# A change to a kernel

A Trainium2 kernel in Tile for eight cores. Each change is traced through the code before it is run; then its result is given, and at the end why.

## The inputs

From the reference program:

~~~python
D_MODEL = 2048
BATCH = 1
SEQ = 256
DEPTH = 1
CHUNK = 64
Q_BLOCK = 128
CONV_WIDTH = D_MODEL // 2
ATTN_WIDTH = D_MODEL - CONV_WIDTH
CONV_KERNEL = 31
N_HEADS = 8
V_HEAD_DIM = ATTN_WIDTH // N_HEADS
QK_HEAD_DIM = V_HEAD_DIM // 2
D_FF = 5632
N_MOD = 9
IN_WIDTH = 2 * CONV_WIDTH + 3 * ATTN_WIDTH
EPS = 1e-6
NEG_INF = -1e30
kernel_name = 'hybrid_conformer_diffattn_macaron_block'
_drawn_inputs = setup_float32
def setup_float32(seed: int = 0) -> dict:
    key = jax.random.key(0)
    ks = jax.random.split(key, 26)
    f32 = jnp.float32
    D, L = D_MODEL, DEPTH
    def nrm(k, shape, std):
        return jax.random.normal(k, shape, f32) * std
    return {
        'x': nrm(ks[0], (BATCH, SEQ, D), 1.0),
        'c': nrm(ks[1], (BATCH, D), 1.0),
        'w_ada': nrm(ks[2], (L, D, N_MOD * D), 0.5 * D ** -0.5),
        'b_ada': nrm(ks[3], (L, N_MOD * D), 0.01),
        'g_pre': 1.0 + nrm(ks[4], (L, 3, D), 0.02),
        'g_post': 1.0 + nrm(ks[5], (L, 3, D), 0.02),
        'w_ffn1_gate': nrm(ks[6], (L, D, D_FF), D ** -0.5),
        'w_ffn1_up': nrm(ks[7], (L, D, D_FF), D ** -0.5),
        'w_ffn1_down': nrm(ks[8], (L, D_FF, D), D_FF ** -0.5),
        'w_in': nrm(ks[9], (L, D, IN_WIDTH), D ** -0.5),
        'b_in_conv': nrm(ks[10], (L, 2 * CONV_WIDTH), 0.02),
        'w_dw': nrm(ks[11], (L, CONV_KERNEL, CONV_WIDTH), CONV_KERNEL ** -0.5),
        'b_dw': nrm(ks[12], (L, CONV_WIDTH), 0.02),
        'conv_ln_g': 1.0 + nrm(ks[13], (L, CONV_WIDTH), 0.02),
        'conv_ln_b': nrm(ks[14], (L, CONV_WIDTH), 0.02),
        'lam_q1': nrm(ks[15], (L, QK_HEAD_DIM), 0.1),
        'lam_k1': nrm(ks[16], (L, QK_HEAD_DIM), 0.1),
        'lam_q2': nrm(ks[17], (L, QK_HEAD_DIM), 0.1),
        'lam_k2': nrm(ks[18], (L, QK_HEAD_DIM), 0.1),
        'subln_g': 1.0 + nrm(ks[19], (L, V_HEAD_DIM), 0.02),
        'w_out': nrm(ks[20], (L, CONV_WIDTH + ATTN_WIDTH, D), (CONV_WIDTH + ATTN_WIDTH) ** -0.5),
        'w_ffn2_gate': nrm(ks[21], (L, D, D_FF), D ** -0.5),
        'w_ffn2_up': nrm(ks[22], (L, D, D_FF), D ** -0.5),
        'w_ffn2_down': nrm(ks[23], (L, D_FF, D), D_FF ** -0.5),
    }
def setup_float32(seed=0):
    import zlib
    import numpy as np
    out = dict(_drawn_inputs(seed))
    spreads = {}
    factors = {'b_ada': 3.969,
     'g_pre': 6.218,
     'g_post': 7.78,
     'b_in_conv': 22.445,
     'b_dw': 8.0,
     'conv_ln_g': 36.788,
     'conv_ln_b': 37.711,
     'lam_q1': 4.996,
     'lam_k1': 6.773,
     'lam_q2': 5.318,
     'lam_k2': 8.0,
     'subln_g': 34.344}
    for name, (base, spread) in spreads.items():
        noise = np.random.default_rng([zlib.crc32(name.encode()), seed]).standard_normal(out[name].shape)
        drawn = base * np.exp(spread * noise) if base else spread * noise
        out[name] = __import__('jax').numpy.asarray(drawn.astype(out[name].dtype))
    for name, factor in factors.items():
        out[name] = (out[name] * factor).astype(out[name].dtype)
    return out
def setup_inputs():
    return {k: jnp.asarray(v).astype(jnp.bfloat16) for k, v in setup_float32(0).items()}
~~~

## The kernel

This version passes the check below.

~~~python
import numpy as np
import concourse.bass as bass
import concourse.tile as tile
from concourse import mybir
from concourse.masks import make_identity
BF = mybir.dt.bfloat16
F16 = mybir.dt.float16
F32 = mybir.dt.float32
I32 = mybir.dt.int32
AF = mybir.ActivationFunctionType
ALU = mybir.AluOpType
AX = mybir.AxisListType
GROUPS = [list(range(8))]
ALL8 = ("core_a", "core_b", "hbm")
D = 2048
KT = 16
SEQ = 256
FF = 704
EPS = 1e-6
NEG = -1e30
NH = 2
TG = SEQ // NH
TO = TG // 8
LAM_INIT = 0.8 - 0.6
LEAD = 6
def input_shard_spec():
    return {
        "c": (None, ALL8),
        "w_ada": (None, ALL8, None),
        "w_ffn1_gate": (None, None, ALL8),
        "w_ffn1_up": (None, None, ALL8),
        "w_ffn1_down": (None, ALL8, None),
        "w_ffn2_gate": (None, None, ALL8),
        "w_ffn2_up": (None, None, ALL8),
        "w_ffn2_down": (None, ALL8, None),
        "w_dw": (None, None, ALL8),
        "b_dw": (None, ALL8),
        "conv_ln_g": (None, ALL8),
        "conv_ln_b": (None, ALL8),
    }
def kernel(tc: tile.TileContext, ins: dict, outs: list) -> None:
    import contextlib
    nc = tc.nc
    pid = nc.partition_id()
    ET = mybir.EngineType
    with contextlib.ExitStack() as es:
        es.enter_context(nc.allow_low_precision("bf16 operands"))
        es.enter_context(nc.allow_non_contiguous_dma(reason="small vectors"))
        es.enter_context(tc.manual_schedule(engines={ET.PE, ET.Activation, ET.DVE, ET.Pool, ET.SP}))
        _body(tc, nc, es, pid, ins, outs[0])
def _body(tc, nc, es, pid, ins, out):
    cp = es.enter_context(tc.sbuf_pool(name="const", bufs=1))
    wgu = es.enter_context(tc.sbuf_pool(name="wgu", bufs=16))
    wdp = es.enter_context(tc.sbuf_pool(name="wdp", bufs=5))
    wap = es.enter_context(tc.sbuf_pool(name="wap", bufs=3))
    wk = es.enter_context(tc.sbuf_pool(name="work", bufs=1))
    wk2 = es.enter_context(tc.sbuf_pool(name="work2", bufs=2))
    pmm = es.enter_context(tc.psum_pool(name="pmm", bufs=6))
    pst = es.enter_context(tc.psum_pool(name="pst", bufs=2))
    def mmps():
        return pmm.tile([128, 512], F32, name="mm")
    def stps():
        return pst.tile([128, 512], F32, name="st")
    def trps(dt=BF):
        return pst.tile([128, 1024], dt, name="tr", tag="st")
    INFLIGHT = [3200]
    loads = []
    def sync_dep(a, b, why):
        tc.add_manual_dep(a.ins, b.ins.name,
                          mybir.DependencyInfo(mybir.DependencyClass.Sync, mybir.DependencyReason.DATA), reason=why)
    def load(dst, src, n, after=None):
        i = nc.sync.dma_start(out=dst, in_=src)
        t = n * 3.03
        for p, d in reversed(loads):
            t += d
            if t > INFLIGHT[0]:
                sync_dep(i, p, "bounded DMA queue")
                break
        if after is not None:
            sync_dep(i, after, "exchange first")
        loads.append((i, n * 3.03))
    ada_w = {}
    def load_ada(i):
        t = wap.tile([128, 2, D], BF, name="ada")
        for j in range(2):
            for q in range(2):
                load(t[:, j, q * 1024:(q + 1) * 1024],
                     ins["w_ada"][0, j * 128:(j + 1) * 128, i * D + q * 1024:i * D + (q + 1) * 1024], 262)
        ada_w[i] = t
    def load_gu(l):
        res = []
        for kt in range(KT):
            t = wgu.tile([128, 2, FF], BF, name="gu")
            for a, n in enumerate(("gate", "up")):
                load(t[:, a, :], ins[f"w_ffn{l}_{n}"][0, kt * 128:(kt + 1) * 128, :], 180, pend0[2] if l == 1 and kt == 0 else None)
            res.append(t)
            if l == 1 and kt == 0:
                load_x(1)
        return res
    wd_tail = cp.tile([128, D], BF, name="wd_tail")
    def load_d(l):
        res = [wdp.tile([128, D], BF, name="wd") for _ in range(5)] + [wd_tail]
        for q in range(2):
            for i in range(6):
                n = 128 if i < 5 else 64
                load(res[i][0:n, q * 1024:(q + 1) * 1024], ins[f"w_ffn{l}_down"][0, i * 128:i * 128 + n, q * 1024:(q + 1) * 1024], 2 * n)
        return res
    stc = cp.tile([2, 128], BF, name="stc")
    nc.sync.dma_start(out=stc[:], in_=ins["c"][0].rearrange("(j p) -> j p", p=128))
    load_ada(1)
    load_ada(0)
    xs = []
    xt = cp.tile([128, 2, D], BF, name="xt", tag="xt")
    def load_x(i, after=None):
        t = xt[:, i, :]
        for q in range(2):
            load(t[:, q * 1024:(q + 1) * 1024], ins["x"][0, i * 128:(i + 1) * 128, q * 1024:(q + 1) * 1024], 262, after)
        xs.append(t)
    load_x(0)
    nc.scalar.preload_act_table_set("natural_log_exp_and_others")
    stA = cp.tile([96, 128], BF, name="stA")
    nc.scalar.dma_start(out=stA[0:48, :], in_=ins["g_pre"][0].rearrange("l (k p) -> (l k) p", p=128))
    nc.scalar.dma_start(out=stA[48:96, :], in_=ins["g_post"][0].rearrange("l (k p) -> (l k) p", p=128))
    stB = cp.tile([128, 128], BF, name="stB")
    nc.scalar.dma_start(out=stB[:], in_=ins["b_ada"][0, 0:16384].rearrange("(k p) -> k p", p=128))
    stC = cp.tile([16, 128], BF, name="stC")
    nc.scalar.dma_start(out=stC[:], in_=ins["b_ada"][0, 16384:18432].rearrange("(k p) -> k p", p=128))
    ident = cp.tile([128, 128], BF, name="ident")
    make_identity(nc, ident[:])
    ones_d = cp.tile([128, 128], BF, name="ones_d")
    nc.vector.memset(ones_d[:], 1.0 / D)
    ones_v = cp.tile([128, 128], BF, name="ones_v")
    nc.vector.memset(ones_v[:], 1.0 / 128.0)
    ones_f = cp.tile([128, 128], F32, name="ones_f")
    nc.vector.memset(ones_f[:], 1.0)
    ones_c = cp.tile([128, 1], F32, name="ones_c")
    nc.vector.memset(ones_c[:], 1.0 / 1024.0)
    nc.vector.memset(wd_tail[64:128, :], 0.0)
    sg = cp.tile([128, 6, TG], F32, name="sg")
    nc.vector.memset(sg[64:128, 5, :], 0.0)
    at = []
    for g in range(NH):
        t = cp.tile([128, 6, TG], BF, name=f"at{g}")
        nc.vector.memset(t[64:128, 5, :], 0.0)
        at.append(t)
    epsv = cp.tile([128, 1], F32, name="epsv")
    nc.vector.memset(epsv[:], EPS)
    def rstd_of(ms, n, name, scale=1.0):
        y = wk2.tile([128, n], F32, name=f"ny_{name}")
        nc.scalar.activation(y[:], ms, AF.Ln, bias=epsv[:, 0:1], scale=scale)
        nc.scalar.activation(y[:], y[:], AF.Exp, scale=-0.5)
        return y
    def sigmoid_in(dst, src, bias=0.0):
        nc.vector.tensor_scalar(dst, src, bias, -44.0, ALU.add, ALU.max)
    def sigmoid_out(dst):
        nc.scalar.activation(dst, dst, AF.Exp, scale=-1.0)
        nc.scalar.activation(dst, dst, AF.Ln, bias=1.0)
        nc.scalar.activation(dst, dst, AF.Exp, scale=-1.0)
    def sigmoid(dst, src, bias=0.0):
        sigmoid_in(dst, src, bias)
        sigmoid_out(dst)
    ps = trps()
    nc.tensor.transpose(ps[:, 0:2], stc[:, :], ident[0:2, 0:2])
    cT = cp.tile([128, 2, 2], BF, name="cT")
    cth = cp.tile([128, 2], F32, name="cth")
    sigmoid(cth[:], ps[:, 0:2])
    nc.vector.tensor_mul(cth[:], cth[:], ps[:, 0:2])
    nc.vector.tensor_copy(cT[:, :, 0], cth[:])
    nc.vector.tensor_sub(cT[:, :, 1], cth[:], cT[:, :, 0])
    NV = 37
    stD = cp.tile([NV, 128], BF, name="stD")
    table = np.zeros((8, 128, TO + 1), np.float32)
    for r in range(8):
        table[r, r * TO:(r + 1) * TO, 0:TO] = np.eye(TO)
        table[r, :, TO] = -(2.0 ** -(r + 1.0))
    table_d = nc.inline_tensor(table.reshape(8 * 128, TO + 1), name="per_core")
    tablet = cp.tile([128, TO + 1], F32, name="tablet")
    nc.scalar.dma_start(out=tablet[:], in_=table_d[bass.ds(pid * 128, 128), :])
    nslope = tablet[:, TO:TO + 1]
    nc.scalar.dma_start(out=stD[0:31, :], in_=ins["w_dw"][0])
    nc.scalar.dma_start(out=stD[31:32, :], in_=ins["b_dw"][:, :])
    nc.scalar.dma_start(out=stD[32:33, :], in_=ins["conv_ln_g"][:, :])
    nc.scalar.dma_start(out=stD[33:34, :], in_=ins["conv_ln_b"][:, :])
    nc.scalar.dma_start(out=stD[34:35, :], in_=ins["subln_g"][:, :])
    nc.scalar.dma_start(out=stD[35:37, :], in_=ins["b_in_conv"][0].rearrange("(a c) -> a c", a=2)[:, bass.ds(pid * 128, 128)])
    gpp = cp.tile([128, 96], F32, name="gpp")
    bada = cp.tile([128, 144], F32, name="bada")
    ps = trps()
    nc.tensor.transpose(ps[:, 0:96], stA[:, :], ident[0:96, 0:96])
    nc.vector.tensor_copy(gpp[:], ps[:, 0:96])
    ps = trps()
    nc.tensor.transpose(ps[:, 0:128], stB[:, :], ident[:, :])
    nc.tensor.transpose(ps[:, 128:144], stC[:, :], ident[0:16, 0:16])
    nc.vector.tensor_copy(bada[:], ps[:, 0:144])
    mod, ada_rec = {}, {}
    class Stage:
        def __init__(self, name, outs, n):
            self.cm = tc.collective(replica_groups=GROUPS, shared_outs=outs, sems=n, stream=name)
            self.cc = self.cm.__enter__()
            self.free = list(self.cc.sems)
        def send(self, dst, src, **kw):
            sem = self.free.pop(0)
            inc = self.cc.remote_dma_broadcast_einops(dst, src, remote_sem=sem, **kw)
            self.cc.wait_inc(sem, inc, acquire=[dst])
            return self.cc.last_trigger
        def close(self):
            assert not self.free
            self.cm.__exit__(None, None, None)
    def ada_buf(ids):
        return cp.tile([128, 8, len(ids) * 16], F32, name=f"adar{ids[0]}")
    def rr_bufs():
        return [wk.tile([128, 2, 8, 8 * TO], BF, name=f"rr{g}") for g in range(NH)]
    def ada_send(st, ids, rec):
        n = len(ids)
        part = cp.tile([128, n * 16], F32, name=f"adap{ids[0]}")
        ps = stps()
        for a, i in enumerate(ids):
            w = ada_w[i]
            for m in range(16):
                for j in range(2):
                    nc.tensor.matmul(ps[:, (a * 16 + m) * 2:(a * 16 + m) * 2 + 2], lhsT=w[:, j, m * 128:(m + 1) * 128],
                                     rhs=cT[:, j, :], start=j == 0, stop=j == 1)
        red = nc.vector.tensor_reduce(part[:], ps[:, 0:n * 32].rearrange("p (f u) -> p f u", u=2), AX.X, ALU.add)
        st.send(rec[:], part[:], repeat="R p f -> S p R f")
        return ids, rec, red
    def ada_recv(pending):
        ids, rec, _ = pending
        n = len(ids)
        res = cp.tile([128, n * 16], F32, name=f"adas{ids[0]}")
        nc.vector.tensor_reduce(res[:], rec[:].rearrange("p r f -> p f r"), AX.X, ALU.add)
        for a, i in enumerate(ids):
            m = cp.tile([128, 16], F32, name=f"mod{i}")
            nc.vector.tensor_add(m[:], res[:, a * 16:(a + 1) * 16], bada[:, i * 16:(i + 1) * 16])
            mod[i] = m
    def scale_vec(i, l):
        t = cp.tile([128, 16], F32, name=f"A{l}")
        nc.vector.scalar_tensor_tensor(t[:], mod[i][:], 1.0, gpp[:, l * 16:(l + 1) * 16], ALU.add, ALU.mult)
        return t
    def gate_vec(i, l, f):
        t = cp.tile([128, 16], F32, name=f"G{l}")
        nc.vector.scalar_tensor_tensor(t[:], mod[i][:], f, gpp[:, 48 + l * 16:48 + (l + 1) * 16], ALU.mult, ALU.mult)
        return t
    h1 = cp.tile([128, KT, SEQ], F16, name="h1", tag="h1")
    def x_stats(i):
        junk = wk.tile([128, D], BF, name="junk", tag=f"rr{i}")
        ss = wk2.tile([128, 1], F32, name="ss")
        nc.scalar.activation(junk[:], xs[i], AF.Square, accum_out=ss[:])
        return rstd_of(ss[:], 1, "x", scale=1.0 / D)
    def x_diag(r):
        dg = wk2.tile([128, 128], F16, name="dg")
        nc.vector.tensor_scalar(dg[:], ident[:], r[:, 0:1], None, ALU.mult)
        return dg
    def x_mod(i, dg, q):
        ps = mmps() if i or q < 3 else stps()
        for k in range(4):
            kt = q * 4 + k
            nc.tensor.matmul(ps[:, k * 128:(k + 1) * 128], lhsT=xs[i][:, kt * 128:(kt + 1) * 128], rhs=dg[:], start=True, stop=True)
        yield
        for k in range(4):
            kt = q * 4 + k
            dst = h1[:, kt, i * 128:(i + 1) * 128]
            if (q % 2 if i else q == 3):
                nc.scalar.activation(dst, ps[:, k * 128:(k + 1) * 128], AF.Identity, bias=S1[:, kt:kt + 1], scale=A1[:, kt:kt + 1])
            else:
                nc.vector.tensor_scalar(dst, ps[:, k * 128:(k + 1) * 128], A1[:, kt:kt + 1], S1[:, kt:kt + 1], ALU.mult, ALU.add)
        yield
    rec = ada_buf([1, 0])
    st = Stage("s0", [rec[:]], 1)
    pend0 = ada_send(st, [1, 0], rec)
    st.close()
    dg0 = x_diag(x_stats(0))
    xm = [x_mod(0, dg0, q) for q in range(4)]
    for q in range(4):
        next(xm[q])
    wg1 = load_gu(1)
    r1 = x_stats(1)
    ada_recv(pend0)
    A1 = scale_vec(1, 0)
    S1 = mod[0]
    for q in range(4):
        next(xm[q])
    dg1 = x_diag(r1)
    load_ada(2)
    wd1 = load_d(1)
    load_ada(4)
    load_ada(3)
    def gu_tiles():
        return [mmps() for _ in range(3)]
    def gu_step(wg, pts, h, g, kt):
        for i in range(5):
            for a in range(2):
                c = (i % 2) * 256 + a * 128
                nc.tensor.matmul(pts[i // 2][:, c:c + 128], lhsT=wg[kt][:, a, i * 128:(i + 1) * 128], rhs=h(kt, g),
                                 start=kt == 0 and c == 0, stop=kt == KT - 1, skip_group_check=True)
    def gu_tail(wg, pts, h, g):
        for kt in range(KT):
            for a in range(2):
                nc.tensor.matmul(pts[2][64 * a:64 * a + 64, 256:384], lhsT=wg[kt][:, a, 640:704], rhs=h(kt, g),
                                 start=False, stop=kt == KT - 1, skip_group_check=True)
    def swiglu(pts, g):
        v = [p[:].rearrange("p (i a t) -> p i a t", i=2, a=2) for p in pts]
        parts = [(128, 0, 2, v[0][:, :, 0, :], v[0][:, :, 1, :]), (128, 2, 2, v[1][:, :, 0, :], v[1][:, :, 1, :]),
                 (128, 4, 1, v[2][:, 0:1, 0, :], v[2][:, 0:1, 1, :]),
                 (64, 5, 1, pts[2][0:64, 256:384].unsqueeze(1), pts[2][64:128, 256:384].unsqueeze(1))]
        for h in range(2):
            for q, i, n, gate, up in parts[2 * h:2 * h + 2]:
                nc.vector.tensor_scalar(sg[0:q, i:i + n, :], gate, -44.0, None, ALU.max)
            t = sg[:, 0:4, :] if h == 0 else sg[:, 4:6, :]
            nc.scalar.activation(t, t, AF.Exp, scale=-1.0)
            nc.scalar.activation(t, t, AF.Ln, bias=1.0)
            nc.scalar.activation(t, t, AF.Exp, scale=-1.0)
        yield
        for h in range(2):
            for q, i, n, gate, up in parts[2 * h:2 * h + 2]:
                nc.vector.tensor_mul(sg[0:q, i:i + n, :], sg[0:q, i:i + n, :], gate)
                nc.vector.tensor_mul(at[g][0:q, i:i + n, :], sg[0:q, i:i + n, :], up)
            yield
    def down(wd, g):
        def contract(ps, m):
            for i in range(6):
                nc.tensor.matmul(ps, lhsT=wd[i][:, m * 128:(m + 1) * 128], rhs=at[g][:, i, :], start=i == 0, stop=i == 5)
        return contract
    def scatter(st, rec, contract, g):
        for c in range(2):
            snd = wk2.tile([128, 8, 8, TO], BF, name=f"snd{g}")
            for b in range(2):
                ps = mmps()
                for mm in range(4):
                    contract(ps[:, mm * 128:(mm + 1) * 128], c * 8 + b * 4 + mm)
                    if mm == 1:
                        yield
                src = ps[:].rearrange("p (m s t) -> p s m t", m=4, s=8)
                if b:
                    nc.scalar.copy(snd[:, :, 4 * b:4 * b + 4], src)
                else:
                    nc.vector.tensor_copy(snd[:, :, 4 * b:4 * b + 4], src)
                    yield
            st.send(rec[:, c], snd[:].rearrange("p s m t -> p s (m t)"), rearrange="R p S f -> S p R f")
            yield
    def bt(v):
        return v[:].unsqueeze(2).to_broadcast([128, KT, TO])
    def bk(v):
        return v[:].unsqueeze(1).to_broadcast([128, KT, TO])
    def mean_sq(src_sq):
        ps = stps()
        for kt in range(KT):
            nc.tensor.matmul(ps[:, 0:TO], lhsT=ones_d[:], rhs=src_sq[:, kt, :], start=kt == 0, stop=kt == KT - 1)
        return rstd_of(ps[:, 0:TO], TO, "t")
    xres = []
    xfs = {}
    def residual(rec, g, G, last=False):
        yps = stps()
        for c in range(2):
            for r in range(8):
                nc.tensor.matmul(yps[:, c * 8 * TO:(c + 1) * 8 * TO], lhsT=ident[:], rhs=rec[:, c, r, :], start=r == 0, stop=r == 7)
        y3 = yps[:, 0:KT * TO].rearrange("p (k t) -> p k t", t=TO)
        sq = wk2.tile([128, KT, TO], BF, name="sq")
        nc.scalar.activation(sq[:], y3, AF.Square)
        t1 = wk2.tile([128, KT, TO], F32, name="t1")
        nc.vector.tensor_mul(t1[:], y3, bt(G))
        yield
        r = mean_sq(sq)
        nc.vector.tensor_mul(t1[:], t1[:], bk(r))
        if last:
            xfs[g] = wk2.tile([128, KT, TO], BF, name="xf")
            nc.vector.tensor_add(xfs[g][:], xres[g][:], t1[:])
        else:
            nc.vector.tensor_add(xres[g][:], xres[g][:], t1[:])
        yield
    def mod_later(i):
        return lambda: mod[i]
    def next_h(st, hr, hout, g, A, S):
        xr = xres[g]
        sq = wk2.tile([128, KT, TO], BF, name="sq")
        nc.scalar.activation(sq[:], xr[:], AF.Square)
        t1 = wk2.tile([128, KT, TO], F32, name="t1")
        nc.vector.tensor_mul(t1[:], xr[:], bt(A))
        yield
        r = mean_sq(sq)
        nc.vector.tensor_mul(t1[:], t1[:], bk(r))
        hs = wk2.tile([128, KT, TO], F16, name="hs")
        nc.vector.tensor_add(hs[:], t1[:], bt(S() if callable(S) else S))
        for c in range(2):
            st.send(hr[:, c], hs[:, c * 8:(c + 1) * 8, :].rearrange("p k t -> p (k t)"), repeat="R p f -> S p R f")
        v = hr[:].rearrange("p c r (k t) -> p c k r t", t=TO)
        hout[g] = lambda kt: v[:, kt // 8, kt % 8]
        yield
    def chain(*gens):
        for x in gens:
            yield from x
    def step(gen, n=1):
        for _ in range(n):
            next(gen, None)
    def drain(gen):
        for _ in gen:
            pass
    def middle_prep():
        sel = cp.tile([128, TO], BF, name="sel")
        nc.vector.tensor_copy(sel[:], tablet[:, 0:TO])
        for g in range(NH):
            xr = cp.tile([128, KT, TO], F32, name=f"xr{g}")
            ps = stps()
            for kt in range(KT):
                nc.tensor.matmul(ps[:, kt * TO:(kt + 1) * TO], lhsT=xs[g][:, kt * 128:(kt + 1) * 128], rhs=sel[:], start=True, stop=True)
            nc.vector.tensor_copy(xr[:], ps[:, 0:KT * TO].rearrange("p (k t) -> p k t", t=TO))
            xres.append(xr)
        biasm = cp.tile([128, 2, 256], F32, name="biasm")
        nc.gpsimd.iota(biasm[:], pattern=[[128, 2], [-1, 256]], base=0, channel_multiplier=1,
                       allow_small_or_imprecise_dtypes=True)
        nc.scalar.activation(biasm[:], biasm[:], AF.Abs)
        nc.vector.tensor_scalar(biasm[:], biasm[:], nslope, None, ALU.mult)
        nc.vector.memset(biasm[0:64, 0, 64:256], NEG)
        nc.vector.memset(biasm[0:64, 1, 192:256], NEG)
        ps = trps()
        nc.tensor.transpose(ps[:, 0:NV], stD[:, :], ident[0:NV, 0:NV])
        svec = cp.tile([128, NV], F32, name="svec")
        nc.vector.tensor_copy(svec[:], ps[:, 0:NV])
        v_wdw, v_bdw, v_lng, v_lnb = svec[:, 0:31], svec[:, 31:32], svec[:, 32:33], svec[:, 33:34]
        v_bina, v_bing = svec[:, 35:36], svec[:, 36:37]
        v_sub = cp.tile([128, 1], F32, name="v_sub")
        nc.vector.tensor_scalar(v_sub[:], svec[:, 34:35], 1.0 - LAM_INIT, None, ALU.mult)
        lp = cp.tile([1, 2, 64], F32, name="lp")
        nc.vector.tensor_mul(lp[:], lamt[:, 0:4:2, :], lamt[:, 1:4:2, :])
        ls = cp.tile([1, 2], F32, name="ls")
        nc.vector.tensor_reduce(ls[:], lp[:], AX.X, ALU.add)
        nc.scalar.activation(ls[:], ls[:], AF.Exp)
        lam1 = cp.tile([1, 1], F32, name="lam1")
        nc.vector.tensor_sub(lam1[:], ls[:, 0:1], ls[:, 1:2])
        nc.vector.tensor_scalar(lam1[:], lam1[:], LAM_INIT, None, ALU.add)
        diag = cp.tile([128, 31, 128], BF, name="diag", tag="xt")
        for k in range(31):
            if k % 2:
                nc.scalar.mul(diag[:, k, :], ident[:], v_wdw[:, k:k + 1])
            else:
                nc.vector.tensor_scalar(diag[:, k, :], ident[:], v_wdw[:, k:k + 1], None, ALU.mult)
        return v_bdw, v_lng, v_lnb, v_bina, v_bing, v_sub, lam1, biasm, diag
    hh = lambda kt, g: h1[:, kt, g * TG:(g + 1) * TG]
    ptA = gu_tiles()
    for kt in range(LEAD):
        gu_step(wg1, ptA, hh, 0, kt)
        if kt >= LEAD - 2:
            for q in range(2):
                drain(x_mod(1, dg1, 2 * (kt - LEAD + 2) + q))
    lamt = cp.tile([1, 4, 64], BF, name="lamt")
    for i, n in enumerate(("lam_q1", "lam_k1", "lam_q2", "lam_k2")):
        nc.scalar.dma_start(out=lamt[:, i, :], in_=ins[n][:, :])
    ptB = None
    for kt in range(LEAD, KT):
        gu_step(wg1, ptA, hh, 0, kt)
        if kt == KT - 3:
            v_bdw, v_lng, v_lnb, v_bina, v_bing, v_sub, lam1, biasm, diag = middle_prep()
        if kt >= LEAD:
            if ptB is None:
                ptB = gu_tiles()
            gu_step(wg1, ptB, hh, 1, kt - LEAD)
    gu_tail(wg1, ptA, hh, 0)
    ps = stps()
    nc.tensor.matmul(ps[:, 0:1], lhsT=ones_f[0:1, :], rhs=lam1[:], start=True, stop=True)
    neglam = cp.tile([128, 1], F32, name="neglam")
    nc.vector.tensor_scalar(neglam[:], ps[:, 0:1], -1.0, None, ALU.mult)
    drain(swiglu(ptA, 0))
    w_in = cp.tile([128, KT, 640], BF, name="w_in", tag="w_in")
    def load_win(b):
        for q in range(4):
            load(w_in[:, q * 4:(q + 1) * 4, b * 128:(b + 1) * 128],
                 ins["w_in"][0, q * 512:(q + 1) * 512, bass.ds(pid * 128 + b * 1024, 128)].rearrange("(k p) c -> p k c", p=128), 240)
    lsr = [wk.tile([8, 256], F32, name=f"lsr{g}") for g in range(NH)]
    rec2, rec4, rec5 = ada_buf([2]), ada_buf([4, 3]), ada_buf([5])
    rr = rr_bufs()
    hr = [wk.tile([128, 2, 8, 8 * TO], F16, name=f"hr{g}") for g in range(NH)]
    st = Stage("s1", [t[:] for t in (rec2, rec4, rec5, *rr, *hr, lsr[0])], 12)
    for kt in range(KT - LEAD, KT):
        gu_step(wg1, ptB, hh, 1, kt)
        if kt == KT - 3:
            pend = ada_send(st, [2], rec2)
            load_ada(5)
            for b in (1, 0, 2):
                load_win(b)
    gu_tail(wg1, ptB, hh, 1)
    swB = swiglu(ptB, 1)
    step(swB)
    dA = scatter(st, rr[0], down(wd1, 0), 0)
    step(dA, 2)
    step(swB)
    step(dA, 2)
    drain(swB)
    drain(dA)
    ada_recv(pend)
    G1 = gate_vec(2, 0, 0.5)
    pend = ada_send(st, [4, 3], rec4)
    load_win(3)
    load_win(4)
    load_ada(7)
    w_o = cp.tile([128, 2, D], BF, name="w_o")
    for q in range(2):
        for b in range(2):
            load(w_o[:, b, q * 1024:(q + 1) * 1024], ins["w_out"][0, bass.ds(pid * 128 + b * 1024, 128), q * 1024:(q + 1) * 1024], 262)
    load_ada(6)
    INFLIGHT[0] = 1700
    wg2 = load_gu(2)
    dB = scatter(st, rr[1], down(wd1, 1), 1)
    step(dB, 3)
    RA = residual(rr[0], 0, G1)
    step(RA)
    ada_recv(pend)
    A2, S2 = scale_vec(4, 1), mod[3]
    h2 = {}
    RA = chain(RA, next_h(st, hr[0], h2, 0, A2, S2))
    step(dB)
    step(RA, 2)
    step(dB, 3)
    drain(RA)
    drain(dB)
    pend5 = ada_send(st, [5], rec5)
    RB = chain(residual(rr[1], 1, G1), next_h(st, hr[1], h2, 1, A2, S2))
    vpad = cp.tile([128, 30 + SEQ], BF, name="vpad")
    nc.vector.memset(vpad[:, 0:30], 0.0)
    qT = cp.tile([128, SEQ], F16, name="qT")
    kT = cp.tile([128, SEQ], F16, name="kT")
    vT = cp.tile([128, SEQ], BF, name="vT")
    v_tok = cp.tile([128, 2, 128], BF, name="v_tok")
    def proj(ps, b, g):
        for kt in range(KT):
            nc.tensor.matmul(ps, lhsT=w_in[:, kt, b * 128:(b + 1) * 128], rhs=h2[g](kt), start=kt == 0, stop=kt == KT - 1)
    def conv_path(lnr, g):
        ps = mmps()
        proj(ps[:, 0:128], 1, g)
        th = wk.tile([128, 2, TG], F32, name="th")
        sigmoid(th[:, 0, :], ps[:, 0:128], bias=v_bing)
        yield
        ps = mmps()
        proj(ps[:, 0:128], 0, g)
        nc.vector.scalar_tensor_tensor(vpad[:, 30 + g * TG:30 + (g + 1) * TG], ps[:, 0:128], v_bina, th[:, 0, :], ALU.add, ALU.mult)
        yield
        pc = mmps()
        for k in range(31):
            nc.tensor.matmul(pc[:, 0:TG], lhsT=diag[:, k, :], rhs=vpad[:, k + g * TG:k + (g + 1) * TG], start=k == 0, stop=k == 30)
        cv = wk.tile([128, 2, TG], F32, name=f"cv{g}")
        nc.scalar.activation(cv[:, 1, :], pc[:, 0:TG], AF.Square, bias=v_bdw)
        nc.vector.tensor_scalar(cv[:, 0, :], pc[:, 0:TG], v_bdw, None, ALU.add)
        yield
        ps = stps()
        nc.tensor.matmul(ps[0:1, 0:256], lhsT=ones_c[:, 0:1], rhs=cv[:].rearrange("p a t -> p (a t)"), start=True, stop=True)
        lst = wk.tile([1, 256], F32, name=f"lst{g}")
        nc.scalar.copy(lst[:], ps[0:1, 0:256])
        lns[g].send(lsr[g][:], lst[:], repeat="R p f -> S (R p) f")
        yield
        ps = stps()
        nc.tensor.matmul(ps[:, 0:256], lhsT=ones_f[0:8, :], rhs=lsr[g][:], start=True, stop=True)
        msq = wk.tile([128, TG], F32, name="msq")
        nc.scalar.activation(msq[:], ps[:, 0:TG], AF.Square)
        cn = wk.tile([128, TG], F32, name="cn")
        nc.vector.tensor_sub(cn[:], cv[:, 0, :], ps[:, 0:TG])
        nc.vector.tensor_sub(msq[:], ps[:, TG:256], msq[:])
        nc.vector.tensor_scalar(msq[:], msq[:], 0.0, None, ALU.max)
        yield
        r = rstd_of(msq[:], TG, "o")
        nc.vector.scalar_tensor_tensor(cn[:], cn[:], v_lng, r[:], ALU.mult, ALU.mult)
        th = wk.tile([128, 2, TG], F32, name="th")
        sigmoid_in(th[:, 0, :], cn[:], bias=v_lnb)
        yield
        sigmoid_out(th[:, 0, :])
        ycv = wk.tile([128, TG], BF, name=f"ycv{g}")
        nc.vector.scalar_tensor_tensor(ycv[:], cn[:], v_lnb, th[:, 0, :], ALU.add, ALU.mult)
        lnr[g] = ycv
        yield
    def attn_path(res, g):
        tok = slice(g * TG, (g + 1) * TG)
        nk = TG * (g + 1)
        ps = mmps()
        proj(ps[:, 0:128], 2, g)
        nc.scalar.copy(qT[:, tok], ps[:, 0:128])
        yield
        ps = mmps()
        proj(ps[:, 0:128], 3, g)
        nc.vector.tensor_copy(kT[:, tok], ps[:, 0:128])
        yield
        ps = mmps()
        proj(ps[:, 0:128], 4, g)
        nc.scalar.copy(vT[:, tok], ps[:, 0:128])
        yield
        s = wk2.tile([128, 2, 256], F32, name="s")
        for m in range(2):
            sp = mmps()
            nc.tensor.matmul(sp[:, 0:nk], lhsT=qT[64 * m:64 * m + 64, tok], rhs=kT[64 * m:64 * m + 64, 0:nk], start=True, stop=True)
            nc.vector.scalar_tensor_tensor(s[:, m, 0:nk], sp[:, 0:nk], 0.125, biasm[:, g, 0:nk], ALU.mult, ALU.add)
        pt = trps()
        nc.tensor.transpose(pt[:, 0:128], vT[:, tok], ident[:])
        nc.scalar.copy(v_tok[:, g, :], pt[:, 0:128])
        nmx = wk2.tile([128, 2], F32, name="nmx")
        nc.vector.tensor_reduce(nmx[:], s[:, :, 0:nk], AX.X, ALU.max, negate=True)
        yield
        sm = wk2.tile([128, 2], F32, name="sm")
        for m in range(2):
            nc.scalar.activation(s[:, m, 0:nk], s[:, m, 0:nk], AF.Exp, bias=nmx[:, m:m + 1], accum_out=sm[:, m:m + 1])
        yield
        rs = wk2.tile([128, 2], F32, name="rs")
        nc.vector.reciprocal(rs[:], sm[:])
        nc.vector.tensor_mul(rs[:, 1:2], rs[:, 1:2], neglam[:])
        nc.vector.tensor_scalar(s[:, 1, 0:nk], s[:, 1, 0:nk], rs[:, 1:2], None, ALU.mult)
        ab = wk.tile([128, 256], BF, name="ab")
        nc.vector.scalar_tensor_tensor(ab[:, 0:nk], s[:, 0, 0:nk], rs[:, 0:1], s[:, 1, 0:nk], ALU.mult, ALU.add)
        yield
        pt = trps()
        for kb in range(g + 1):
            nc.tensor.transpose(pt[:, kb * 128:(kb + 1) * 128], ab[:, kb * 128:(kb + 1) * 128], ident[:])
        aT = wk.tile([128, 256], BF, name="aT")
        nc.scalar.copy(aT[:, 0:nk], pt[:, 0:nk])
        yield
        po = mmps()
        for kb in range(g + 1):
            nc.tensor.matmul(po[:, 0:128], lhsT=v_tok[:, kb, :], rhs=aT[:, kb * 128:(kb + 1) * 128], start=kb == 0, stop=kb == g)
        sqo = wk2.tile([128, TG], BF, name="sqo")
        nc.scalar.activation(sqo[:], po[:, 0:128], AF.Square)
        yield
        ps = stps()
        nc.tensor.matmul(ps[:, 0:TG], lhsT=ones_v[:], rhs=sqo[:], start=True, stop=True)
        r = rstd_of(ps[:, 0:TG], TG, "o")
        yat = wk.tile([128, TG], BF, name=f"yat{g}")
        nc.vector.scalar_tensor_tensor(yat[:], po[:, 0:128], v_sub[:, 0:1], r[:], ALU.mult, ALU.mult)
        res[g] = yat
        yield
    ycs, yas = {}, {}
    st2 = []
    lns = [st]
    def mix(g):
        def con_o(ps, m):
            nc.tensor.matmul(ps, lhsT=w_o[:, 1, m * 128:(m + 1) * 128], rhs=yas[g][:], start=True, stop=False)
            nc.tensor.matmul(ps, lhsT=w_o[:, 0, m * 128:(m + 1) * 128], rhs=ycs[g][:], start=False, stop=True)
        return scatter(st2[0], rr2[g], con_o, g)
    cA, aA = conv_path(ycs, 0), attn_path(yas, 0)
    cB, aB = conv_path(ycs, 1), attn_path(yas, 1)
    h3 = {}
    def warm(n):
        ps = stps()
        for _ in range(n):
            nc.tensor.matmul(ps[:], lhsT=ident[:], rhs=diag[:, 0:4, :].rearrange("p a b -> p (a b)"), start=True, stop=True)
    warm(7)
    step(cA)
    step(cA)
    step(aA)
    step(cA)
    step(RB)
    step(cA)
    step(aA)
    step(RB, 1)
    step(aA)
    step(RB)
    step(cA)
    step(RB)
    st.close()
    rec7, rec6 = ada_buf([7]), ada_buf([6])
    rr2 = rr_bufs()
    hr2 = cp.tile([128, NH, 2, 8, 8 * TO], F16, name="hr2", tag="h1")
    s2 = Stage("s2", [rec6[:], rec7[:], rr2[0][:], rr2[1][:], lsr[1][:], hr2[:]], 11)
    st2.append(s2)
    lns.append(s2)
    step(aA)
    step(cA)
    pend7 = ada_send(s2, [7], rec7)
    warm(7)
    step(aA, 2)
    step(cA)
    step(aA)
    step(cB)
    step(aA)
    step(cB)
    step(aA)
    step(aB)
    oA = mix(0)
    drain(oA)
    step(aB)
    step(aB)
    step(aB)
    step(cB)
    step(aB, 2)
    ada_recv(pend5)
    ada_recv(pend7)
    G2, A3 = gate_vec(5, 1, 1.0), scale_vec(7, 2)
    RA = chain(residual(rr2[0], 0, G2))
    step(RA)
    step(cB)
    pend6 = ada_send(s2, [6], rec6)
    load_ada(8)
    wd2 = load_d(2)
    step(aB)
    step(RA)
    RA = next_h(s2, hr2[:, 0], h3, 0, A3, mod_later(6))
    step(RA)
    step(aB)
    step(cB)
    ada_recv(pend6)
    step(RA)
    step(cB, 2)
    step(aB)
    oB = mix(1)
    drain(oB)
    S3 = mod[6]
    RB = chain(residual(rr2[1], 1, G2), next_h(s2, hr2[:, 1], h3, 1, A3, mod_later(6)))
    h3f = lambda kt, g: h3[g](kt)
    ptA = gu_tiles()
    for kt in range(KT):
        gu_step(wg2, ptA, h3f, 0, kt)
        if kt in (5, 6, 10):
            step(RB, 2 if kt == 6 else 1)
    drain(RB)
    st2[0].close()
    frs = cp.tile([128, NH, D], BF, name="frs", tag="w_in")
    rec8 = ada_buf([8])
    rr3 = rr_bufs()
    st3 = Stage("s3", [rec8[:], rr3[0][:], rr3[1][:], frs[:]], 9)
    gu_tail(wg2, ptA, h3f, 0)
    drain(swiglu(ptA, 0))
    ptB = gu_tiles()
    for kt in range(KT):
        gu_step(wg2, ptB, h3f, 1, kt)
        if kt == 3:
            pend8 = ada_send(st3, [8], rec8)
    gu_tail(wg2, ptB, h3f, 1)
    swB = swiglu(ptB, 1)
    step(swB)
    dA = scatter(st3, rr3[0], down(wd2, 0), 0)
    step(dA, 2)
    step(swB)
    step(dA, 2)
    drain(swB)
    drain(dA)
    ada_recv(pend8)
    G3 = gate_vec(8, 2, 0.5)
    def finish(g):
        xf = xfs[g]
        ps = trps()
        for q in range(2):
            nc.tensor.transpose(ps[:, q * 128:(q + 1) * 128], xf[:, q * 8:(q + 1) * 8, :].rearrange("p k t -> p (k t)"), ident[:])
        fo = wk2.tile([128, 2, 128], BF, name="fo")
        nc.vector.tensor_copy(fo[:], ps[:, 0:256].rearrange("p (h d) -> p h d", h=2))
        fr = frs[:, g, :]
        for q in range(2):
            st3.send(fr[:, q * 1024:(q + 1) * 1024], fo[:, q, :], repeat="R (k t) d -> S (R t) (k d)", sizes=dict(k=8, t=TO))
        for q in range(2):
            nc.sync.dma_start(out=out[0, g * TG:(g + 1) * TG, q * 1024:(q + 1) * 1024], in_=fr[:, q * 1024:(q + 1) * 1024])
        yield
    dB = scatter(st3, rr3[1], down(wd2, 1), 1)
    step(dB, 3)
    RA = residual(rr3[0], 0, G3, last=True)
    step(RA)
    step(dB)
    step(RA)
    step(dB, 3)
    drain(dB)
    drain(finish(0))
    drain(chain(residual(rr3[1], 1, G3, last=True), finish(1)))
    st3.close()
~~~

## The check

Each version is built for the chip and then run in the instruction-level simulator with its race detector on. The run must end, and the outputs must be finite and agree with the reference within bounds. A version can fail by a data race, a semaphore race, a deadlock, NaN or inf, wrong values, a read of memory that it has not written, or a refusal by the build. The simulator fills memory that was never written with NaN and refuses most reads of bytes that still belong to an earlier tile. Tile gives a tile its slot at its first write; tiles of one tag take their slots in the order in which the code first writes them, while other ready work may be reordered; a deadlock over slots is found when the kernel is built. The race detector takes semaphore waits and drains, with what follows from them, as order. Queue order serves between TensorE's matmuls and transposes, except in the row-tile case below; on another engine it does not order a compute instruction's write after an earlier compute instruction's read, whatever the distance. It also counts as data races, when nothing orders them, two engines on one PSUM bank and 32-partition quadrant, reads included; two matmuls from different row tiles of one tiling mode into one bank and quadrant; and two Pool instructions in which different Q7 cores both read or both write the same 16 partitions, the cores being counted from each operand's start partition. A wait on an engine's compute instruction covers its earlier compute instructions. Most reads of SBUF or PSUM bytes last written under another tensor's name are refused, padding included.

## Change 1, to the kernel above

~~~diff
--- before.py
+++ after.py
@@ -525,7 +525,7 @@
     def conv_path(lnr, g):
         ps = mmps()
         proj(ps[:, 0:128], 1, g)
-        th = wk.tile([128, 2, TG], F32, name="th")
+        th = wk.tile([128, 1, TG], F32, name=f"th{g}")
         sigmoid(th[:, 0, :], ps[:, 0:128], bias=v_bing)
         yield
         ps = mmps()
@@ -556,7 +556,7 @@
         yield
         r = rstd_of(msq[:], TG, "o")
         nc.vector.scalar_tensor_tensor(cn[:], cn[:], v_lng, r[:], ALU.mult, ALU.mult)
-        th = wk.tile([128, 2, TG], F32, name="th")
+        th = wk.tile([128, 1, TG], F32, name=f"th{g}")
         sigmoid_in(th[:, 0, :], cn[:], bias=v_lnb)
         yield
         sigmoid_out(th[:, 0, :])
@@ -638,15 +638,13 @@
     warm(7)
     step(cA)
     step(cA)
-    step(aA)
+    step(RB)
     step(cA)
     step(RB)
+    step(RB)
+    step(aA)
     step(cA)
     step(aA)
-    step(RB, 1)
-    step(aA)
-    step(RB)
-    step(cA)
     step(RB)
     st.close()
     rec7, rec6 = ada_buf([7]), ada_buf([6])
@@ -655,54 +653,59 @@
     s2 = Stage("s2", [rec6[:], rec7[:], rr2[0][:], rr2[1][:], lsr[1][:], hr2[:]], 11)
     st2.append(s2)
     lns.append(s2)
+    ada_recv(pend5)
+    G2 = gate_vec(5, 1, 1.0)
+    step(aA)
     step(aA)
     step(cA)
+    step(aA)
+    step(cA)
+    step(aA)
+    step(cB)
+    step(cA)
+    step(cB)
     pend7 = ada_send(s2, [7], rec7)
-    warm(7)
-    step(aA, 2)
-    step(cA)
-    step(aA)
-    step(cB)
-    step(aA)
-    step(cB)
+    step(aA)
+    step(aB)
+    step(aA)
     step(aA)
     step(aB)
     oA = mix(0)
     drain(oA)
-    step(aB)
-    step(aB)
-    step(aB)
     step(cB)
-    step(aB, 2)
-    ada_recv(pend5)
     ada_recv(pend7)
-    G2, A3 = gate_vec(5, 1, 1.0), scale_vec(7, 2)
-    RA = chain(residual(rr2[0], 0, G2))
+    A3 = scale_vec(7, 2)
+    RA = residual(rr2[0], 0, G2)
     step(RA)
     step(cB)
+    step(aB)
+    step(RA)
     pend6 = ada_send(s2, [6], rec6)
     load_ada(8)
     wd2 = load_d(2)
     step(aB)
-    step(RA)
     RA = next_h(s2, hr2[:, 0], h3, 0, A3, mod_later(6))
     step(RA)
     step(aB)
     step(cB)
     ada_recv(pend6)
+    S3 = mod[6]
     step(RA)
-    step(cB, 2)
-    step(aB)
-    oB = mix(1)
-    drain(oB)
-    S3 = mod[6]
-    RB = chain(residual(rr2[1], 1, G2), next_h(s2, hr2[:, 1], h3, 1, A3, mod_later(6)))
+    step(aB)
+    step(cB)
+    step(aB)
+    step(cB)
+    step(aB)
+    step(aB)
+    RB = chain(residual(rr2[1], 1, G2), next_h(s2, hr2[:, 1], h3, 1, A3, S3))
     h3f = lambda kt, g: h3[g](kt)
     ptA = gu_tiles()
     for kt in range(KT):
         gu_step(wg2, ptA, h3f, 0, kt)
-        if kt in (5, 6, 10):
-            step(RB, 2 if kt == 6 else 1)
+        if kt == 1:
+            drain(mix(1))
+        if kt in (6, 7, 10):
+            step(RB, 2 if kt == 7 else 1)
     drain(RB)
     st2[0].close()
     frs = cp.tile([128, NH, D], BF, name="frs", tag="w_in")
~~~

### Trace

1. Inventory.
- Both `th` hunks: `[128, 2, TG]` tag `th` becomes `[128, 1, TG]` tags `th0`, `th1`, in `wk` (one slot per tag).
- First schedule hunk: `RB` steps move ahead of `aA`; fewer `aA` and `cA` steps come before `st.close()`.
- Second schedule hunk: `ada_recv(pend5)` and G2 move up; `pend7` moves down; the second `warm(7)` goes; `aA/cA/aB/cB/RA` are reordered; `S3` is passed directly; `mix(1)` moves into the gate/up loop at kt 1; the `RB` steps move to kt 6, 7, 10. Touched: tags `mm` (6 banks), `st` (2 banks), the `work` tags, and the sems of s1 (12) and s2 (11).

2. `th` space and contents. Each tile is 128 x 4 = 512 bytes per partition, so two tags take 1024, as the old single tile did. Only `th[:, 0, :]` is ever written or read, and `sigmoid_in` writes all of it before `sigmoid_out` reads. Nothing indexes `th[:, 1, :]`.

3. Do the generators reach their ends? `conv_path` has 7 yields, `attn_path` 9, `residual` 2, `next_h` 2. Before `st.close()` the new order is c1 c2 R1 c3 R2 R3 a1 c4 a2 R4. R4 sets `h2[1]`; c4 sends `lsr[0]` through `lns[0]`, which is s1. After the close: a3 a4 c5 a5 c6 a6 B1 c7 B2, `pend7`, a7 b1 a8 a9 b2, `mix(0)`, where B is `cB` and b is `aB`. `yas[0]` exists at a9 and `ycs[0]` at c7, both ahead of `mix(0)`. B1 and b1 read `h2[1]` after R4.

4. The rest: B3, residual step 1, B4, b3, residual step 2, `pend6`, b4, next_h step 1, b5, B5, `ada_recv(pend6)`, next_h step 2, b6 B6 b7 B7 b8 b9. That is 7 `cB` and 9 `aB` steps, so `ycs[1]` and `yas[1]` exist before kt 1 runs `drain(mix(1))`. The old chain around the residual held the same two steps, so `next_h` sees a finished `xres[0]`.

5. Semaphore counts. s1: rec2 1, first scatter 2, rec4 1, second scatter 2, `next_h` 0 2, rec5 1, `lsr[0]` 1, `next_h` 1 2: 12, each popped before `st.close()`. s2: rec7 1, mix(0) 2, `lsr[1]` 1 (B4, after `lns.append(s2)`), rec6 1, `next_h` 0 2, mix(1) 2, `next_h` 1 2: 11. The last pair goes at kt 10, before `st2[0].close()`. Every send pops its own semaphore, so no two sends of one stage share one, and the order is the same on all cores.

6. Reads after a close: c5 now reads `lsr[0]` after `st.close()`. Is the arrival still waited for? `self.cc.wait_inc(sem, inc, acquire=[dst])` is recorded in `send` itself, before the close, and names `lsr[0]` as what it acquires. The printed lines make the consumer's order hang on that acquire rather than on the stage being open.

7. One-slot `work` tags under interleaving. `th0` is first written at c1, last read at c2, written again at c6 and read at c7. B1 falls between c6 and c7 and would have wanted the old shared tag while c6's tile still had a reader ahead; `th1` removes that conflict. `cn` and `msq` are opened at c5, and `cn` is last read at c7; B5 comes much later. `ab` of b6 follows its reader a7, and `aT` of b7 follows a8. `cv`, `lst`, `ycv` and `yat` carry g in the name. No new tile waits on a reader placed after it.

8. Two-slot tags. `s`: a4 and b4 are two tiles in two slots. `t1` and `sq` pass across a yield in R1 to R2 and R3 to R4, with no further `t1` or `sq` opened between. `ny_o` is consumed inside the step that makes it. `snd1` of mix(1) reuses the buffers of `dB`, whose sends belong to the finished s1.

9. PSUM `mm` at kt 1: `ptA` holds 3 banks until `swiglu`, and mix(1) opens 4 more tiles, one after another. Would the fourth need a bank of `ptA`, whose reader waits for matmuls that lie behind it on TensorE? Slots come from a free pool, and each scatter tile is copied out by VectorE or ScalarE before the next but two is needed; 3 + 3 = 6 banks suffice. The first gate/up pass has this same load: `ptA` open while `x_mod(1, ...)` opens four `mm` tiles. So the fourth tile takes a bank already evacuated.

10. Accumulation across the insertion. The `ptA` groups stay open while mix(1) issues matmuls with `start=True`. The Trainium skill states that `first_mm` clears bits over one 2 KiB bank and the written quadrants only. mix(1)'s tiles are whole other banks, so `ptA`'s partial sums keep their bits.

11. PSUM `st` (2 banks): each `stps`/`trps` tile is read by VectorE or ScalarE code in the same step that writes it. `po` is an `mm` tile crossing a yield: a8 to a9 and b8 to b9 are adjacent, so nothing comes between.

12. Cross-engine cycles. TensorE at kt 0 waits for `hr2[:, 0]`, sent by every core before its loop. `residual(rr2[1])` at kt 6 waits for mix(1) of all cores, sent at kt 1, with no dependence on kt 2 onward. `ada_recv(pend5)` waits on sends traced before `RB` was built. `pend7` is sent before mix(0) and received after it; `ada_w[7]` was loaded long before. `load_ada(8)` takes the slot of `ada_w[5]`, whose reader is `pend5`. No wait points forward.

13. Neighbours in shared tensors. B2 writes `vpad` columns 158 to 285, while c3 reads up to 30 + 127 = 157. b2 writes `kT` columns 128 to 255, while a4 reads 0 to 127. Tile tracks these dependencies anyway.

14. Values. `S3 = mod[6]` follows `ada_recv(pend6)`, and `S2` was already passed as a plain tile, so `S() if callable(S) else S` takes the tile. G2 needs `mod[5]`, made by the line above it; A3 needs `mod[7]`, received just before. The removed `warm(7)` wrote a PSUM tile no one reads. At kt 6, 7, 7, 10 `RB` runs its four steps, and `h3[1]` is set before `ptB`'s gate/up pass.

15. Forecast. No fault survives. The riskiest new access is mix(1)'s four `mm` tiles beside the open `ptA`, closed by the free-pool slots and the copies in `scatter`; next is the c6/B1/c7 interleave, closed by `name=f"th{g}"`. The version is expected to pass.

Verdict before the run: it passes the check (chance of passing: 91 in 100).

### Result

The version passed the check.

## Why change 1 passed

A near version deadlocked:

~~~text
concourse.bass_interp.DeadlockException: Deadlock detected!
Tile th_1822 (needed by I-1823, InstTensorScalarPtr from kernel.py::154) is waiting for a slot of tag 'th' (without tag= or offset=, a tile's tag is its name) of pool 'work' (bufs=1); all of that tag's slots are held by th_1797.
If the tiles on a line above must be live at the same time, raise bufs= for their tag or give some of them another tag.
Core 0, ins I-1824, InstActivation from kernel.py::156 deadlocked waiting for instruction I-1823, InstTensorScalarPtr from kernel.py::154 to complete in instruction I-1824
[cut]
~~~

From that version to this one:

~~~diff
--- before.py
+++ after.py
@@ -526,5 +526,5 @@
         ps = mmps()
         proj(ps[:, 0:128], 1, g)
-        th = wk.tile([128, 2, TG], F32, name="th")
+        th = wk.tile([128, 1, TG], F32, name=f"th{g}")
         sigmoid(th[:, 0, :], ps[:, 0:128], bias=v_bing)
         yield
@@ -557,5 +557,5 @@
         r = rstd_of(msq[:], TG, "o")
         nc.vector.scalar_tensor_tensor(cn[:], cn[:], v_lng, r[:], ALU.mult, ALU.mult)
-        th = wk.tile([128, 2, TG], F32, name="th")
+        th = wk.tile([128, 1, TG], F32, name=f"th{g}")
         sigmoid_in(th[:, 0, :], cn[:], bias=v_lnb)
         yield
~~~

The place most likely to break is the crossing of the two convolution generators. The new order runs `conv_path` 0 as far as `sigmoid_in(th[:, 0, :], cn[:], bias=v_lnb)`, then the first `step(cB)`, and only then the `step(cA)` whose `sigmoid_out(th[:, 0, :])` reads that tile. Both halves then have a `th` alive.

The line that keeps this right is `th = wk.tile([128, 1, TG], F32, name=f"th{g}")`: each half has its own tag, hence its own slot in `wk` with `bufs=1`.

The near version differs only in these two allocations, with one tag `th`. Its message says `th_1822` waits for the slot held by `th_1797`. By the code, these are half 1's first `th` and half 0's second. The 24 numbers between them fit what the code makes there: one `sigmoid_in`, the two tiles and four instructions of `aA`'s sixth step, one `mm` tile and the 16 matmuls of `proj`. The `tensor_scalar` I-1823 cannot start, and I-1824, an activation, waits for it. Half 0's own activations come after it on ScalarE, and the last reader of half 0's tile, the `scalar_tensor_tensor` into `ycv`, comes after I-1823 on VectorE, so the slot is never freed.

The rule, one tag's tiles share `bufs` slots and one is freed only after its last accessor, comes from Tile and the message. The kernel before the change kept a single tag safe by order: `cA`'s seventh step preceded the first `step(cB)`. Space is equal, two times 512 bytes against 1024.

On a chip. No chip run of this version is shown, and a pass in the simulator leaves that open.

The trace in hindsight. The forecast was right. Step 7 decided it: it found `B1` between `c6` and `c7` and named `th1` as what removes the conflict, which the near version's deadlock bears out.

Step 11 is false in "each `stps`/`trps` tile is read by VectorE or ScalarE code in the same step that writes it": the tile in `warm` is never read, and `x_mod(0, dg0, 3)` reads its `stps` tile after a `yield`. The change deletes the second `warm` call and leaves the first and `x_mod` where they were.

The other counts hold on recounting: 12 and 11 sends, 7 and 9 steps, six `mm` banks, columns 158 to 285. Step 6 holds: `wait_inc` only declares the coming count, and this core's later reads of the buffer in `acquire=` wait for it. The kernel before the change already read `rec5` after `st.close()`.

To carry over. When steps of two generators are reordered so that one starts between another's write and read of a `bufs=1` tile, check that the tag differs per generator or that the slot's last reader is issued before the next first write.
